# A change to a kernel

A Trainium2 kernel in Tile. Each change is traced through the code before it is run; then its result is given, and at the end why.

## The inputs

From the reference program:

~~~python
D_MODEL = 1024
BATCH = 1
SEQ = 256
DEPTH = 2
CHUNK = 64
EPS = 1e-6
POOL_WINDOWS = (2, 4, 8, 16)
POOL_GROUP = D_MODEL // 4
POOL_WIDTH = 4 * POOL_GROUP
SGU_LEN = 128
SGU_HEAD_DIM = 128
SGU_WIDTH = D_MODEL
SGU_HEADS = SGU_WIDTH // SGU_HEAD_DIM
GLA_HEADS = 4
GLA_KW = D_MODEL // 2
GLA_VW = D_MODEL
GLA_DK = GLA_KW // GLA_HEADS
GLA_DV = GLA_VW // GLA_HEADS
GLA_RANK = 16
GLA_TAU = 16.0
SB_HEAD_DIM = 128
SB_WIDTH = D_MODEL
SB_HEADS = SB_WIDTH // SB_HEAD_DIM
SB_QBLOCK = 128
EVEN_SIZES = (POOL_WIDTH, SGU_WIDTH, SGU_WIDTH, POOL_WIDTH + SGU_WIDTH)
ODD_SIZES = (GLA_KW, GLA_KW, GLA_VW, GLA_RANK, SB_WIDTH, SB_WIDTH, SB_WIDTH, GLA_VW + SB_WIDTH)
EVEN_IN = sum(EVEN_SIZES)
ODD_IN = sum(ODD_SIZES)
EVEN_MIX = POOL_WIDTH + SGU_WIDTH
ODD_MIX = GLA_VW + SB_WIDTH
N_EVEN = (DEPTH + 1) // 2
N_ODD = DEPTH // 2
DEPTH_2 = 1
MIX_WIDTH = D_MODEL
D_CONV = MIX_WIDTH // 2
D_SSM = MIX_WIDTH - D_CONV
CONV_HEAD_DIM = 64
CONV_HEADS = D_CONV // CONV_HEAD_DIM
def setup_inputs(seed=0):
    out = dict(first_inputs(seed))
    for name, value in second_inputs(seed + 1).items():
        if name != "x":
            out[name + "_2"] = value
    return out
def setup_inputs(seed=0):
    import zlib
    import numpy as np
    out = dict(_drawn_inputs(seed))
    spreads = {}
    factors = {'pool_scale': 4.191,
     'sgu_norm_g': 8.0,
     'sgu_b': 3.499,
     'gla_gate_b': 8.0,
     'gla_norm_g': 8.0,
     'ffn1_norm_2': 7.069,
     'lambda_re_2': 64.0,
     'lambda_im_2': 22.832,
     'log_dt_2': 26.8,
     'ssm_b_re_2': 32.608,
     'ssm_b_im_2': 33.008,
     'ssm_c_re_2': 34.808,
     'ssm_c_im_2': 32.248,
     'glu_b_2': 28.426,
     'out_norm_conv_2': 27.477,
     'out_norm_ssm_2': 24.925,
     'ffn2_norm_2': 8.0}
    for name, (base, spread) in spreads.items():
        noise = np.random.default_rng([zlib.crc32(name.encode()), seed]).standard_normal(out[name].shape)
        drawn = base * np.exp(spread * noise) if base else spread * noise
        out[name] = __import__('jax').numpy.asarray(drawn.astype(out[name].dtype))
    for name, factor in factors.items():
        out[name] = (out[name] * factor).astype(out[name].dtype)
    return out
~~~

## The kernel

This version passes the check below. Parts that the changes do not touch are left out, as marked.

~~~python
import math
from collections import deque
from contextlib import ExitStack
from itertools import chain
import numpy as np
import concourse.bass as bass
import concourse.tile as tile
from concourse import mybir
from concourse._compat import with_exitstack
F32 = mybir.dt.float32
F32R = mybir.dt.float32r
U32 = mybir.dt.uint32
# ... lines 13 to 16 left out
D = 1024
T = 256
# ... lines 19 to 22 left out
COLS = {}
_at = 0
for _n, _w in (
    ("c", 8), ("cond", 8),
    ("ada0_sc", 8), ("ada0_sh", 8), ("g0", 8),
    ("ada1_sc", 8), ("ada1_sh", 8), ("g1", 8),
# ... lines 29 to 35 stand in the diff
):
# ... lines 37 to 43 stand in the diff
    return np.ascontiguousarray(w).reshape(-1, 128, 2048)
def _units_out(w):
    k = w.shape[0]
    w = w.reshape(k // 256, 2, 128, 1024).transpose(0, 2, 1, 3)
    return np.ascontiguousarray(w).reshape(-1, 128, 2048)
def _col(v):
    return np.asarray(v).reshape(-1, 128).T
def host_arrays(i):
# ... lines 52 to 54 left out
    a["x"] = i["x"].reshape(2, 128, D)
# ... lines 56 to 58 left out
    a["poolw"] = i["pool_w"][0].reshape(4, 2, 128, 256).transpose(2, 0, 1, 3).reshape(1, 128, 2048)
    w = i["odd_in_w"][0]
    s = w[:, 2064:5136].reshape(D, 3, 2, 512)
    parts = [w[:, 1024:2048], s[:, 0, 0], s[:, 1, 0], w[:, 0:1024], s[:, 2, 0], s[:, 0, 1], s[:, 1, 1], s[:, 2, 1]]
    a["wo"] = _units_in(np.concatenate(parts + [w[:, 5136:]], 1))
    a["wglr"] = w[:, 2048:2064].reshape(8, 128, 16).transpose(1, 0, 2)
    a["gatew"] = i["gla_gate_w"][0]
    a["woo"] = _units_out(i["odd_out_w"][0])
    for n in ("1", "2"):
        wg = i[f"ffn{n}_w_gate_2"][0].reshape(D, NFF, 1, 256)
        wu = i[f"ffn{n}_w_up_2"][0].reshape(D, NFF, 1, 256)
        a[f"wf{n}"] = _units_in(np.concatenate([wg, wu], 2).reshape(D, 2 * DFF))
# ... lines 71 to 74 left out
    a["glu"] = i["glu_w_2"][0].reshape(4, 128, 512).transpose(1, 0, 2).reshape(1, 128, 2048)
    ada = i["ada_w"].reshape(2, D, 3, D)
    wm = i["w_mod_2"][0].reshape(D, 9, D)
# ... lines 78 to 80 left out
    ab = i["ada_b"].reshape(2, 3, D)
    bm = i["b_mod_2"][0].reshape(9, D)
    two = lambda v: np.concatenate([v.T, v.T], 0)
    val = {
        "c": _col(i["c"][0]), "cond": _col(i["cond_2"][0]),
        "ada0_sc": _col(ab[0, 1]), "ada0_sh": _col(ab[0, 0]), "g0": _col(i["norm_g"][0]),
        "ada1_sc": _col(ab[1, 1]), "ada1_sh": _col(ab[1, 0]), "g1": _col(i["norm_g"][1]),
        "m_sh1": _col(bm[0]), "m_sc1": _col(bm[1]), "m_sh2": _col(bm[3]), "m_sc2": _col(bm[4]),
        "m_sh3": _col(bm[6]), "m_sc3": _col(bm[7]),
# ... lines 90 to 96 stand in the diff
        "lre": two(i["lambda_re_2"][0]), "lim": two(i["lambda_im_2"][0]),
        "ldt": np.broadcast_to(i["log_dt_2"][0][None], (128, 32)),
        "sg": np.repeat(np.array([-1.0, 1.0], f), 64)[:, None],
        "nsg": np.repeat(np.array([1.0, -1.0], f), 64)[:, None],
        "one": np.ones((128, 1), f), "mhalf": np.full((128, 2), -0.5, f),
# ... lines 102 to 109 stand in the diff
    a["bc"] = np.stack([np.concatenate([br, bi]), np.concatenate([bi, br]),
                        np.concatenate([cr, ci]), np.concatenate([ci, cr])], 1)
    r = np.arange(128)
    sw = np.zeros((128, 128), f)
    sw[r, (r + 64) % 128] = 1
    cst = [np.eye(128), np.ones((128, 128)), r[:, None] > r[None, :], sw, r[:, None] < r[None, :],
           (r[:, None] <= r[None, :]) & (r[:, None] // 64 == r[None, :] // 64),
           np.tile(np.arange(T) % 64 != 0, (128, 1))]
    a["cst"] = np.ascontiguousarray(np.concatenate([np.asarray(m, f) for m in cst], 1))
    t = np.arange(T)
    pt = np.zeros((4, T, T), f)
    for g, wd in enumerate(WINDOWS):
        cnt = np.minimum(t + 1, wd)
        for tt in range(T):
            pt[g, tt - cnt[tt] + 1:tt + 1, tt] = np.float32(1.0) / np.float32(cnt[tt])
            pt[g, tt, tt] -= 1
    a["pt"] = np.concatenate([pt[:, 0:128, 0:128].transpose(1, 0, 2).reshape(128, 512),
                              pt[:, 128:, 128:].transpose(1, 0, 2).reshape(128, 512)], 1)
    a["pcorner"] = pt[:, 0:128, 128:144].transpose(1, 0, 2)
    return {k: np.ascontiguousarray(v) for k, v in a.items()}
def build(ctx, tc, I, out, dbg=None):
# ... lines 131 to 133 left out
    rawp = pool("rawp", 4)
# ... lines 135 to 137 left out
    yp = pool("yp", 3)
# ... lines 139 to 146 left out
    V, A, P, PE = nc.vector, nc.scalar, nc.gpsimd, nc.tensor
    ctx.enter_context(tc.manual_schedule())
    big = lambda shape, name: bigp.tile(shape, F32, tag="big", name=name)
    t2 = lambda shape, name: tp.tile(shape, F32, tag="t2", name=name)
    aux = lambda shape, name: paux.tile(shape, F32, tag="aux", name=name)
    bank = lambda shape, name: pacc.tile(shape, F32, tag="acc", name=name)
    mmt = lambda shape, name: pmm.tile(shape, F32, tag="mm", name=name)
    tslice = lambda t: slice(t * 128, t * 128 + 128)
    cols = cp.tile([128, NCOLS], F32, name="cols")
    nc.sync.dma_start(cols, I["cols"])
    col = lambda n, j=None, w=1: (
        cols[:, COLS[n][0]:COLS[n][0] + COLS[n][1]] if j is None else cols[:, COLS[n][0] + j:COLS[n][0] + j + w])
    x = [xp.tile([128, D], F32, name=f"x{t}") for t in range(2)]
    cst = cp.tile([128, 6 * 128 + T], F32, name="cst")
    ident, ones, tri, swap, strict, glam = (cst[:, 128 * j:128 * j + 128] for j in range(6))
    cstart = cst[:, 768:768 + T]
    xh = xp.tile([128, 8, T], F32R, name="xh")
    xl = xp.tile([128, 8, T], F32R, name="xl")
    sil = cp.tile([128, 16], F32, name="sil")
    c1, c2 = sil[:, 0:8], sil[:, 8:16]
    def row(n):
        r = bcp.tile([128, D], F32, tag="bc", name=f"row_{n}", bufs=1)
        j = ROWS.index(n)
        nc.sync.dma_start(r, I["rows"][j:j + 1, :].to_broadcast([128, D]))
        return r
    class Clock:
        def __init__(self):
            self.n, self.due = 0, deque()
        def after(self, n, fn):
            self.due.append((self.n + n, fn))
        def run(self):
            later = deque()
            while self.due:
# ... lines 180 to 182 left out
                else:
                    later.append((at, fn))
# ... lines 185 to 190 left out
    after = clock.after
# ... lines 192 to 196 left out
    def silu(dst, src):
        A.activation(dst, src, AF.Silu)
        table[0] = None
    def split(dst_hi, dst_lo, src):
        A.activation(dst_hi, src, AF.Copy)
        V.tensor_tensor(dst_lo, src, dst_hi.bitcast(F32), ALU.subtract)
    class Stream:
# ... lines 204 to 207 left out
        def add(self, kind, src, use=None):
# ... lines 209 to 212 left out
                raw = rawp.tile([128, 2048], F32, tag="raw", name="raw")
# ... lines 214 to 219 left out
        def one(self, defer=None):
            self.load()
            kind, _, use = self.items[self.at]
# ... lines 223 to 253 left out
        def take(self, n):
            while len(self.ready) < n:
                self.one()
            return [self.ready.popleft() for _ in range(n)]
# ... lines 258 to 262 left out
    S = Stream()
    def block(release=0, units=1, mods=True):
        S.done(release)
        clock.run()
        if mods:
            next(side[0], None)
        S.tick(units, mods)
        clock.n += 1
# ... lines 271 to 276 left out
    def mod(kind, b, cv, bias, name, g=None, half=False, early=False):
        st = {}
        def use(u):
            def run(raw):
                if u == 0:
                    if not early:
                        settle(1)
                    st["acc"] = big([128, D], "macc") if early else accp.tile([128, D], F32, tag="acc", name="macc")
                acc = st["acc"]
                for jj in range(2):
                    j = 2 * u + jj
                    src = raw[:, jj * D:(jj + 1) * D]
                    if j == 0:
                        A.activation(acc, src, AF.Copy, scale=cv[:, 0:1])
                    else:
                        V.scalar_tensor_tensor(acc, src, cv[:, j:j + 1], acc, ALU.mult, ALU.add)
                if u == 3:
                    pending.append(final)
                    if not early:
                        after(4, lambda: settle(0 if pending and pending[0] is final else 1))
            return run
        def final():
            acc = st["acc"]
            if kind == "gate":
                G = bcp.tile([128, D], F32, tag="gate", name=f"G_{name}")
                for h in range(2):
                    c = slice(h * 512, h * 512 + 512)
                    ps = aux([128, 512], "pgate")
                    PE.matmul(ps, lhsT=ones, rhs=acc[:, c], start=True, stop=False)
                    for k in range(4):
                        PE.matmul(ps[:, k * 128:k * 128 + 128], lhsT=col(bias, 4 * h + k).to_broadcast([128, 128]),
                                  rhs=ident, start=False, stop=k == 3)
                    A.activation(G[:, c], ps, AF.Copy, scale=0.5 if half else 1.0)
                mods["G_" + name] = G
                return
            ps = aux([128, 8], "pcol")
            for k in range(8):
                PE.matmul(ps[:, k:k + 1], lhsT=acc[:, k * 128:(k + 1) * 128], rhs=ones[:, 0:1], start=True, stop=True)
            v = cp.tile([128, 8], F32, name=f"{kind}_{name}")
            mods[f"{kind}_{name}"] = v
            def add():
                V.tensor_tensor(v, ps, col(bias), ALU.add)
                if kind == "S":
                    V.scalar_tensor_tensor(v, v, 1.0, col(g), ALU.add, ALU.mult)
# ... lines 321 to 324 left out
    def weave(ws, ms, lead=2, trail=8):
        n, m, k = len(ws) - trail, len(ms), 0
        for j, w in enumerate(ws):
# ... lines 328 to 331 left out
    def load_ssm(raw, n, h):
        nc.sync.dma_start(raw, ssm[n][h])
    W = lambda arr, us: [("w", arr[u], None) for u in us]
    chunk_units = lambda arr, cs: W(arr, [2 * c + h for c in cs for h in range(2)])
    for it in mod("S", 0, c1, "ada0_sc", "e", g="g0", early=True) + mod("H", 1, c1, "ada0_sh", "e", early=True):
        S.add(*it)
# ... lines 338 to 347 stand in the diff
            o += chunk_units(wi, [c]) + W(wd, [c - 2])
        return o + W(wd, [NFF - 2, NFF - 1])
    weave(chunk_units(I["we"], range(6)) + [("f", I["poolw"][0], None)] + gate_order(I["we"], 6, I["weo"], EG),
          mod("S", 3, c1, "ada1_sc", "o", g="g1") + mod("H", 4, c1, "ada1_sh", "o")
          + mod("gate", 2, c1, "ada0_g", "e"), lead=4, trail=4)
    weave(chunk_units(I["wo"], range(10)) + gate_order(I["wo"], 10, I["woo"], OG),
          mod("S", 6, c2, "m_sc1", "f1", g="n_f1") + mod("H", 7, c2, "m_sh1", "f1")
          + mod("gate", 5, c1, "ada1_g", "o") + mod("gate", 8, c2, "m_g1", "f1", half=True)
          + mod("S", 9, c2, "m_sc2", "m", g="n_mix") + mod("H", 10, c2, "m_sh2", "m"), lead=6, trail=4)
    weave(ffn_order(I["wf1"], I["wd1"]), mod("gate", 11, c2, "m_g2", "m")
          + mod("S", 12, c2, "m_sc3", "f2", g="n_f2") + mod("H", 13, c2, "m_sh3", "f2"), lead=6, trail=6)
    weave(chunk_units(I["wm"], range(3)), [])
    for n, then in (("dW", chunk_units(I["wm"], [3])), ("dV", [])):
# ... lines 361 to 364 left out
    weave(ffn_order(I["wf2"], I["wd2"]), mod("gate", 14, c2, "m_g3", "f2", half=True), lead=6, trail=6)
    wg = cp.tile([128, 8, 16], F32, name="wglr")
    wgh, wgl = (cp.tile([128, 8, 16], F32R, name=n) for n in ("wglrh", "wglrl"))
    def rstd_of(ss, n):
        w, parts = ss.shape[1], ss.shape[2]
        ms = sp.tile([128, w], F32, tag="ms", name="ms")
        if parts == 2:
# ... lines 372 to 378 left out
    def sumsq(src, ss):
        junk = tp.tile([128, D], F32, tag="xn", name="junk", bufs=1)
        A.activation(junk[:, 0:src.shape[-1]], src, AF.Square, accum_out=ss)
    def new_ss(w=1, parts=1):
        return sp.tile([128, w, parts], F32, tag=f"ss{w}{parts}", name="ss")
    def norm_a(t, ss):
        r = rstd_of(ss, D)
        xn = tp.tile([128, D], F32, tag="xn", name="xn", bufs=1)
        V.tensor_scalar(xn, x[t], r, None, ALU.mult)
        return xn
    def norm_b(xn, alloc=None):
        ps = [(alloc or aux)([128, 4, 128], "pT") for _ in range(2)]
        for k in range(8):
            PE.transpose(ps[k // 4][:, k % 4, :], xn[:, k * 128:(k + 1) * 128], ident)
        return ps
    def norm_c(t, ps, name):
        Sc, H = mods["S_" + name], mods["H_" + name]
        hs = [t2([128, 4, 128], "hT") for _ in range(2)]
        for k in range(4):
            A.activation(hs[0][:, k, :], ps[0][:, k, :], AF.Identity, scale=Sc[:, k:k + 1], bias=H[:, k:k + 1])
            V.tensor_scalar(hs[1][:, k, :], ps[1][:, k, :], Sc[:, 4 + k:5 + k], H[:, 4 + k:5 + k], ALU.mult, ALU.add)
        for hf in range(2):
            split(xh[:, hf * 4:hf * 4 + 4, tslice(t)], xl[:, hf * 4:hf * 4 + 4, tslice(t)], hs[hf])
    def mm3(ps, ah, al, bh, bl, start, stop):
        PE.matmul(ps, lhsT=ah, rhs=bh, start=start, stop=False)
        PE.matmul(ps, lhsT=ah, rhs=bl, start=False, stop=False)
        PE.matmul(ps, lhsT=al, rhs=bh, start=False, stop=stop)
    def tok(us, t, wait=False, mid=None, mods=True, steps=None):
        ps = mmt([128, 512], "ptok")
        ks = [(k, us[k // 4], slice((k % 4) * 512, (k % 4) * 512 + 512)) for k in range(8)]
        if wait:
            for k, (hi, _), c in ks:
                PE.matmul(ps, lhsT=xh[:, k, tslice(t)], rhs=hi[:, c], start=k == 0, stop=False)
                PE.matmul(ps, lhsT=xl[:, k, tslice(t)], rhs=hi[:, c], start=False, stop=False)
            for k, (_, lo), c in ks:
                PE.matmul(ps, lhsT=xh[:, k, tslice(t)], rhs=lo[:, c], start=False, stop=k == 7)
        else:
            for k, (hi, lo), c in ks:
                if steps is not None and k in steps:
                    steps[k]()
                if k == 4 and mid is not None:
                    mid()
                if k == 4 and mid is None and steps is None:
                    S.done(t)
                    S.tick(1, mods)
                mm3(ps, xh[:, k, tslice(t)], xl[:, k, tslice(t)], hi[:, c], lo[:, c], k == 0, k == 7)
        return ps
    class Chan:
        def __init__(self, us, q, wait=False):
            self.ps = mmt([128, 2, T], "pchan")
            self.todo = deque()
            for j in range(2):
                three = [[], [], []]
                for k in range(8):
                    hi, lo = us[k // 4]
                    o = (k % 4) * 512 + (2 * q + j) * 128
                    c = slice(o, o + 128)
                    for n, (a, b) in enumerate(((hi[:, c], xh), (hi[:, c], xl), (lo[:, c], xh))):
                        three[n].append((j, a, b[:, k, :]))
                if wait:
                    order = [m for p in zip(*three[:2]) for m in p] + three[2]
                else:
                    order = [m for p in zip(*three) for m in p]
                self.todo += [(j, a, b, n == 0, n == 23) for n, (j, a, b) in enumerate(order)]
        def run(self, n=16):
            for _ in range(min(3 * n, len(self.todo))):
# ... lines 445 to 447 left out
    def chan(us, q):
        r = Chan(us, q)
        r.run(8)
        S.tick(1)
        return r.run(8)
    def first_two(post, mid=None):
        us = [S.take(2), None]
        post(0, 0, tok(us[0], 0, True))
        block(0, 0, mid is None)
        us[1] = S.take(2)
        post(1, 0, tok(us[1], 0, mid=mid))
        block(0, 0, mid is None)
        for j in range(2):
            post(j, 1, tok(us[j], 1, mods=j == 1 or mid is None))
            block(1, 1, j == 1 or mid is None)
    def by_token(post):
        us = S.take(2)
        for t in range(2):
            post(t, tok(us, t))
            block(t)
    def by_channel(post):
        us = S.take(2)
        for q in range(2):
            post(q, chan(us, q))
            block(2 * q, 1 + q)
    class Out:
        def __init__(self):
            self.acc = [[bank([128, 512], f"acc{t}{h}") for h in range(2)] for t in range(2)]
            self.started = [False, False]
        def unit(self, t, u, yh, yl, last=False):
            hi, lo = u
            for k in range(2):
                for h in range(2):
                    c = slice(k * D + h * 512, k * D + h * 512 + 512)
# ... lines 482 to 491 stand in the diff
                c = slice(h * 512, h * 512 + 512)
                tmp = t2([128, 512], "otmp")
                V.tensor_tensor(tmp, self.acc[t][h], gate[:, c], ALU.mult)
# ... lines 495 to 503 stand in the diff
        def __init__(self, name, pre=None):
            self.name, self.pre, self.ps = name, pre, None
        def a(self, t, ss):
            if self.pre is not None:
                ss = self.pre(t, ss)
            self.xn = norm_a(t, ss)
        def b(self, t):
            norm_c(t, norm_b(self.xn), self.name)
    def tail(op, parts, gname, nxt):
        settle()
        G = mods["G_" + gname]
        n = len(parts)
        los = []
        S.tick(2, False)
        for t in range(2):
            for j, (u, y) in enumerate(parts):
                op.unit(t, u, *y[t], last=j == n - 1)
                if j % 2 == 1 and j < n - 1:
                    block(0, 1 - t, t == 0)
                if t == 1:
                    S.done(1)
                    if j < n - 2:
                        S.tick(1, False)
                    elif j == n - 2:
                        nxt.b(0)
                        S.tick(1, False, los)
            ss = op.finish(t, G)
            for lo in los:
                lo()
            S.free(len(los))
# ... lines 534 to 570 stand in the diff
            for t in range(2):
                nc.sync.dma_start(dbg[n][t], x[t])
    def even(nxt_in, nxt):
        sw = big([128, 8, 128], "sguw")
        nc.sync.dma_start(sw, I["sguw"])
# ... lines 576 to 584 stand in the diff
                ss = new_ss()
                sumsq(v[t], ss[:, 0])
# ... lines 587 to 613 stand in the diff
            pTt = big([128, 4, T], "pT")
            for gg in range(2):
                g = 2 * gp + gg
                ps = bank([128, 2, T], "ppool")
                for ct in range(2):
                    cs = slice(g * 256 + ct * 128, g * 256 + ct * 128 + 128)
                    PE.matmul(ps[:, ct, 0:128], lhsT=a[0][:, cs], rhs=pt[:, 0, g, :], start=True, stop=True)
                    PE.matmul(ps[:, ct, 128:256], lhsT=a[1][:, cs], rhs=pt[:, 1, g, :], start=True, stop=False)
# ... lines 622 to 637 stand in the diff
            def post_a(t, ps):
                A.activation(a[t][:, j * 512:j * 512 + 512], ps, AF.Copy)
                if t == 1:
                    if j == 1:
# ... lines 642 to 649 stand in the diff
        glr = gw[:, 512:768]
        v = [big([128, D], f"gv{t}") for t in range(2)]
        def post_v(j, t, ps):
            A.activation(v[t][:, j * 512:j * 512 + 512], ps, AF.Copy)
        first_two(post_v, nxt_in)
        ps = aux([16, T], "pglr")
        for k in range(8):
            mm3(ps, wgh[:, k, :], wgl[:, k, :], xh[:, k, :], xl[:, k, :], k == 0, k == 7)
        A.activation(glr, ps, AF.Copy)
        sq = [[None, None], [None, None]]
        def post_cm(w, hf):
            def post(q, ps):
                if q == 0:
                    sq[hf][w] = big([128, 4, T], "sqk")
                A.activation(sq[hf][w][:, 2 * q:2 * q + 2, :], ps, AF.Copy)
            return post
        st = {}
        el = sp.tile([128, 4, 4], F32, tag="el", name="el", bufs=1)
        def decay():
            B, l = st["B"], st["l"] = big([128, 4, T], "bcum"), big([128, 4, T], "lsig")
            for hp_ in range(2):
                ps = aux([128, 2, T], "pdec")
                for h in range(2):
                    hh = 2 * hp_ + h
                    PE.matmul(ps[:, h, :], lhsT=gw[:, hh * 128:hh * 128 + 128], rhs=glr, start=True, stop=True)
                    V.tensor_scalar(B[:, hh, :], ps[:, h, :], col("gate_b", hh), None, ALU.add)
            A.activation(l, B, AF.Abs)
            after(1, decay2)
        def decay2():
            B, l = st["B"], st["l"]
            log_exp()
            A.activation(l, l, AF.Exp, scale=-1.0)
# ... lines 682 to 685 left out
            after(1, decay3)
        def decay3():
            B, l = st["B"], st["l"]
            eP = st["q"] = big([128, 4, T], "eP")
            A.activation(eP, B, AF.Exp, scale=1.0 / 16)
            B4 = B.rearrange("p h (n c) -> p (h n) c", c=64)
            l4 = l.rearrange("p h (n c) -> p (h n) c", c=64)
            V.tensor_tensor(l4, B4[:, :, 63:64].to_broadcast([128, 16, 64]), B4, ALU.subtract)
            after(1, decay4)
        def decay4():
            B, l = st["B"], st["l"]
            A.activation(l, l, AF.Exp, scale=1.0 / 16)
            A.activation(B, B, AF.Exp, scale=-1.0 / 16)
            V.tensor_copy(el, st["q"].rearrange("p h (n c) -> p h n c", c=64)[:, :, :, 63])
            st["kb"] = B
        def sq0(q, ps):
            post_cm(0, 0)(q, ps)
            if q == 0:
                after(0, decay)
        by_channel(sq0)
        by_channel(post_cm(1, 0))
        def post_q(p, ps):
            s = slice(2 * p, 2 * p + 2)
            V.scalar_tensor_tensor(st["q"][:, s, :], ps, 128.0 ** -0.5, st["q"][:, s, :], ALU.mult, ALU.mult)
        by_channel(post_q)
        def post_k(p, ps):
            s = slice(2 * p, 2 * p + 2)
            V.tensor_tensor(st["kb"][:, s, :], ps, st["kb"][:, s, :], ALU.mult)
            V.tensor_tensor(st["l"][:, s, :], ps, st["l"][:, s, :], ALU.mult)
            if p == 1:
# ... lines 716 to 722 stand in the diff
            for t in range(2):
                ps = aux([128, 4, 128], "pke")
                for h in range(4):
                    PE.transpose(ps[:, h, :], l[:, h, tslice(t)], ident)
                A.activation(ke[t], ps, AF.Copy)
            for t in range(2):
                ps = bank([128, 4, 128], "patt")
                for h in range(4):
                    PE.matmul(ps[:, h, :], lhsT=kb[:, h, tslice(t)], rhs=q[:, h, tslice(t)], start=True, stop=True)
                for h in range(4):
                    V.copy_predicated(att[:, t, h, :], glam.bitcast(U32), ps[:, h, :])
            after(1, lambda: gla_state(0))
        def gla_state(hp_):
            ke = st["ke"]
            Sx = st["S"] = [t2([128, 2, 256], "state") for _ in range(3)]
            for n in range(3):
                t, po = n // 2, (n % 2) * 64
                ps = aux([128, 2, 256], "pst")
                for j in range(2):
                    h = 2 * hp_ + j
                    PE.matmul(ps[:, j, :], lhsT=ke[t][po:po + 64, h, :], rhs=v[t][po:po + 64, h * 256:h * 256 + 256],
                              start=True, stop=True)
                if n == 0:
                    A.activation(Sx[0], ps, AF.Copy)
                else:
                    for j in range(2):
                        h = 2 * hp_ + j
                        V.scalar_tensor_tensor(Sx[n][:, j, :], Sx[n - 1][:, j, :], el[:, h, n:n + 1], ps[:, j, :],
                                               ALU.mult, ALU.add)
            after(1, lambda: gla_out(hp_))
        def gla_out(hp_):
            q, Sx, att = st["q"], st["S"], st["att"]
            for t in range(2):
                ps = bank([128, 2, 256], "pgo")
                for j in range(2):
                    h = 2 * hp_ + j
# ... lines 759 to 764 left out
                    for n in (2 * t, 2 * t + 1):
                        if n == 0:
                            continue
                        po = (n % 2) * 64
                        PE.matmul(ps[po:po + 64, j, :], lhsT=q[:, h, n * 64:n * 64 + 64], rhs=Sx[n - 1][:, j, :],
                                  start=False, stop=True)
                ss = new_ss(2)
                for j in range(2):
                    sumsq(ps[:, j, :], ss[:, j])
# ... lines 774 to 788 stand in the diff
        def sb_z(i):
            hf, h = i // 4, i % 4
            z = aux([128, 384], "pz")
            qT, kT = sq[hf][0][:, h, :], sq[hf][1][:, h, :]
            PE.matmul(z[:, 0:256], lhsT=kT[:, 0:128], rhs=qT, start=True, stop=True)
            PE.matmul(z[:, 256:384], lhsT=kT[:, 128:256], rhs=qT[:, 128:256], start=True, stop=True)
            l = yp.tile([128, 384], F32, tag="yh", name="sbl")
            log_exp()
            A.activation(l, z, AF.Abs, scale=sc)
            A.activation(l, l, AF.Exp, scale=-1.0)
            A.activation(l, l, AF.Ln, bias=1.0)
            lb = yp.tile([128, 384], F32, tag="yl", name="sblb")
            V.tensor_scalar(lb, z, sc, 0.0, ALU.mult, ALU.min)
            V.tensor_tensor(lb, lb, l, ALU.subtract)
            V.scalar_tensor_tensor(l, z, -sc, lb, ALU.mult, ALU.add)
            V.tensor_tensor(diag(l), diag(l), strict2, ALU.mult)
            hd[i] = (lb, l)
        def sb_after(i):
            lb, lm = hd[i]
            pa = aux([128, 384], "paft")
            PE.matmul(pa[:, 0:256], lhsT=tri, rhs=lm[:, 0:256], start=True, stop=False)
            PE.matmul(pa[:, 128:256], lhsT=ones, rhs=lm[:, 256:384], start=False, stop=True)
            PE.matmul(pa[:, 256:384], lhsT=tri, rhs=lm[:, 256:384], start=True, stop=True)
            V.tensor_tensor(lb, lb, pa, ALU.add)
            log_exp()
            A.activation(lb, lb, AF.Exp)
            V.tensor_tensor(diag(lb), diag(lb), strict2, ALU.mult)
        def sb_out(i):
# ... lines 817 to 831 stand in the diff
            for fn, i in zip((sb_out, sb_after, sb_z), plan.popleft()):
                if i is not None:
                    fn(i)
            if plan:
                after(1, sb)
        def post_sv(hf):
            def post(t, ps):
                if t == 0:
                    sv[hf] = big([128, 2, 512], "sv")
                    if hf == 0:
                        after(0, sb)
                A.activation(sv[hf][:, t, :], ps, AF.Copy)
            return post
        by_token(post_sv(0))
# ... lines 846 to 855 stand in the diff
            ys[c] = [yp.tile([128, 2, T], F32R, tag=g, name=g) for g in ("yh", "yl")]
            return ys[c]
        def up_t(c, t, ps):
            if t == 0:
                parts_of(c)
            h, l = ys[c]
# ... lines 862 to 868 stand in the diff
                silu(y, ps)
                return
            y = st["y"]
            h, l = parts_of(c)
            V.tensor_tensor(y, y, ps, ALU.mult)
            split(h, l, y)
        first_two(up_t, nxt_in)
        op = Out()
        part = lambda c, t: [v[:, :, tslice(t)] for v in ys[c]]
        for c in range(2, NFF):
            by_channel(lambda q, ps: up_c(c, q, ps))
# ... lines 880 to 886 stand in the diff
    C1, C2 = 6.28125, 0.0019350051879882812
    C3 = 2.0 * math.pi - C1 - C2
    MAGIC = 12582912.0
    G = 32
    def reduce(E, dst, src, tmp):
        E.tensor_scalar(tmp, src, 1.0 / (2.0 * math.pi), MAGIC, ALU.mult, ALU.add)
        E.tensor_scalar(tmp, tmp, MAGIC, None, ALU.subtract)
        for j, c in enumerate((C1, C2, C3)):
            if E is P:
# ... lines 896 to 901 left out
    def ssm_first():
        keep, work = big([128, D], "par"), big([128, D], "parw")
        at = [0]
# ... lines 905 to 910 left out
        dt, a, ea, em, th, ph, tm, s1, s2, oc, co, nr, den = (tile_s() for _ in range(13))
        ssm["tq"] = tile_s()
        log_exp()
        A.activation(dt, col("ldt"), AF.Exp)
        mul(a, col("lre"), dt)
        mul(th, col("lim"), dt)
        A.activation(ea, a, AF.Exp)
        A.activation(r8, a, AF.Exp, scale=8.0)
        yield
        reduce(P, ph, th, tm)
        mul(den, col("lre"), col("lre"))
        mul(tm, col("lim"), col("lim"))
# ... lines 923 to 925 left out
        A.activation(em, a, AF.Tanh, scale=0.5)
        A.activation(s1, ph, AF.Sin)
        A.activation(s2, ph, AF.Sin, scale=0.5)
# ... lines 929 to 940 left out
        for m in (1, 2, 4):
            bc = lambda v: v[:, m:m + 1, :].to_broadcast([128, m, G])
            lo, hi = slice(1, 1 + m), slice(1 + m, 1 + 2 * m)
# ... lines 944 to 955 left out
        mul(fr, nr, col("lre"))
        mul(tm, ni, col("lim"))
        P.tensor_tensor(fr, fr, tm, ALU.add)
        mul(fi, ni, col("lre"))
        mul(tm, nr, col("lim"))
        P.tensor_tensor(fi, fi, tm, ALU.subtract)
        P.tensor_scalar(fi, fi, col("sg"), None, ALU.mult)
        mul(fr, fr, den)
        mul(fis, fi, den)
        P.tensor_scalar(pi, pi, col("sg"), None, ALU.mult)
# ... lines 966 to 974 left out
        for h in range(2):
            C_, S_, tmp = (t2([128, 16, 32], n) for n in ("rotC", "rotS", "rotT"))
            V.tensor_tensor(S_, t8[:, h * 16:h * 16 + 16].unsqueeze(2).to_broadcast([128, 16, 32]),
                            kio.unsqueeze(1).to_broadcast([128, 16, 32]), ALU.mult)
# ... lines 979 to 981 left out
            A.activation(tmp, C_, AF.Sin, scale=0.5)
# ... lines 983 to 1045 left out
    def ssm_out():
# ... lines 1047 to 1055 left out
        last = None
# ... lines 1057 to 1094 left out
    def mixer(nxt_in, nxt):
        C_, S_, R = ssm["C"], ssm["S"], ssm["R"]
        f2 = lambda v: v.rearrange("p g k -> p (g k)")
        hs = lambda h: slice(h * 16, h * 16 + 16)
# ... lines 1099 to 1146 left out
        us = S.take(2)
# ... lines 1148 to 1162 left out
        ps = tok(ub, 1, steps={1: turn_1, 3: u_chunks, 6: u_steps})
# ... lines 1164 to 1229 left out
        c0, c1 = Chan(uc, 0), Chan(uc, 1)
# ... lines 1231 to 1250 left out
        def scaled(p, src, g, h_, l_):
            for j in range(2):
                A.activation(h_[p][:, j, :], src[:, 2 * p + j, :], AF.Copy, scale=g[:, 2 * p + j:2 * p + j + 1])
            def low():
                for j in range(2):
                    ct = 2 * p + j
# ... lines 1257 to 1259 left out
        def conv(p, ps):
            s = slice(2 * p, 2 * p + 2)
            V.tensor_tensor(cc[:, s, :], ps, cc[:, s, :], ALU.mult)
            yc = t2([128, 2, T], "yc")
# ... lines 1264 to 1267 left out
            for j in range(2):
                ct = 2 * p + j
# ... lines 1270 to 1289 left out
        def unit(acc, t, u, k, h_, l_, mid=None):
            hi, lo = u
            for kk in range(2):
                for h in range(2):
                    c = slice(kk * D + h * 512, kk * D + h * 512 + 512)
                    ct = 2 * k + kk
                    mm3(acc[h], h_[k][:, kk, tslice(t)], l_[k][:, kk, tslice(t)], hi[:, c], lo[:, c], ct == 0, ct == 3)
                if kk == 0 and mid is not None:
                    mid()
# ... lines 1299 to 1311 left out
        def gelu(p):
            s = slice(2 * p, 2 * p + 2)
            for j in range(2):
                ct = 2 * p + j
# ... lines 1316 to 1323 left out
            gh[p], gl[p] = (bigp.tile([128, 2, T], F32R, tag="big", name=n) for n in ("gh", "gl"))
# ... lines 1325 to 1347 left out
        mh, ml = ([yp.tile([128, 2, T], F32R, tag=g, name=g) for _ in range(2)] for g in ("yh", "yl"))
# ... lines 1349 to 1368 left out
        mh2, ml2 = ([bigp.tile([128, 2, T], F32R, tag="big", name=n) for _ in range(2)] for n in ("mh", "ml"))
        for p in range(2):
            ps = mmt([128, 2, T], "pglu")
            for j in range(2):
                ct = 2 * p + j
# ... lines 1374 to 1377 left out
            for j in range(2):
                ct = 2 * p + j
# ... lines 1380 to 1393 left out
        add = finish_conv(0)
# ... lines 1395 to 1404 left out
        add = finish_conv(1)
# ... lines 1406 to 1447 left out
    for add in adds:
# ... lines 1449 to 1460 left out
    def final_g(t, ss):
# ... lines 1462 to 1485 left out
    for _ in side[0]:
# ... lines 1487 to 1501 left out
    I = {
        k: nc.dram_tensor(f"in_{k}_dram", v.shape, mybir.dt.from_np(v.dtype), kind="ExternalInput").ap()
        for k, v in host.items()
    }
# ... lines 1506 to 1510 left out
~~~

## The check

Each version is built for the chip and then run in the instruction-level simulator with its race detector on. The run must end, and the outputs must be finite and agree with the reference within bounds. A version can fail by a data race, a semaphore race, a deadlock, NaN or inf, wrong values, a read of memory that it has not written, or a refusal by the build. The simulator fills memory that was never written with NaN and refuses most reads of bytes that still belong to an earlier tile. Tile gives a tile its slot at its first write; tiles of one tag take their slots in the order in which the code first writes them, while other ready work may be reordered; a deadlock over slots is found when the kernel is built.

## Change 1, to the kernel above

~~~diff
--- before.py
+++ after.py
@@ -29,7 +29,7 @@
     ("m_sh1", 8), ("m_sc1", 8), ("m_sh2", 8), ("m_sc2", 8), ("m_sh3", 8), ("m_sc3", 8),
     ("n_f1", 8), ("n_mix", 8), ("n_f2", 8),
     ("ada0_g", 8), ("ada1_g", 8), ("m_g1", 8), ("m_g2", 8), ("m_g3", 8),
-    ("gate_b", 4), ("sgu_b", 8),
+    ("gate_b", 4), ("gla_g", 8), ("sgu_g", 8), ("pool_s", 8),
     ("conv_w", 12), ("on_conv", 4), ("on_ssm", 4), ("ssm_d", 4), ("glu_b", 4),
     ("lre", 32), ("lim", 32), ("ldt", 32),
     ("sg", 1), ("nsg", 1), ("one", 1), ("mhalf", 2),
@@ -37,7 +37,7 @@
     COLS[_n] = (_at, _w)
     _at += _w
 NCOLS = _at
-ROWS = ["pool_scale", "sgu_g", "gla_g", "final_g", "final_2"]
+ROWS = ["sgu_b", "final_g", "final_2"]
 def _units_in(w):
     k, n = w.shape
     w = w.reshape(k // 512, 4, 128, n // 512, 512).transpose(3, 0, 2, 1, 4)
@@ -90,7 +90,7 @@
         "n_f1": _col(i["ffn1_norm_2"][0]), "n_mix": _col(i["mix_norm_2"][0]), "n_f2": _col(i["ffn2_norm_2"][0]),
         "ada0_g": _col(ab[0, 2]), "ada1_g": _col(ab[1, 2]),
         "m_g1": _col(bm[2]), "m_g2": _col(bm[5]), "m_g3": _col(bm[8]),
-        "gate_b": _col(i["gla_gate_b"][0]), "sgu_b": i["sgu_b"][0].T,
+        "gate_b": _col(i["gla_gate_b"][0]), "gla_g": _col(i["gla_norm_g"][0]), "sgu_g": _col(i["sgu_norm_g"][0]), "pool_s": _col(i["pool_scale"][0]),
         "conv_w": i["conv_w_2"][0].reshape(3, 4, 128).transpose(2, 0, 1).reshape(128, 12),
         "on_conv": _col(i["out_norm_conv_2"][0]), "on_ssm": _col(i["out_norm_ssm_2"][0]),
         "ssm_d": _col(i["ssm_d_2"][0]), "glu_b": _col(i["glu_b_2"][0]),
@@ -102,8 +102,7 @@
     }
     a["cols"] = np.ascontiguousarray(np.concatenate([val[n].astype(f, copy=False) for n in COLS], 1))
     a["rows"] = np.stack([
-        i["pool_scale"][0], i["sgu_norm_g"][0],
-        i["gla_norm_g"][0].reshape(D), i["final_g"], i["final_norm_2"]])
+        i["sgu_b"][0].reshape(D), i["final_g"], i["final_norm_2"]])
     a["sguw"] = i["sgu_w"][0].transpose(2, 0, 1)
     br, bi = (i[f"ssm_b_{n}_2"][0].transpose(1, 0, 2).reshape(64, 512) for n in ("re", "im"))
     cr, ci = (i[f"ssm_c_{n}_2"][0].transpose(2, 0, 1).reshape(64, 512) for n in ("re", "im"))
@@ -338,10 +337,8 @@
     EG = (2, 3, 0, 1)
     OG = (2, 0, 1, 3)
     def gate_order(win, c0, wout, order):
-        o = chunk_units(win, [c0 + order[0], c0 + order[1]])
-        for j in range(2):
-            o += chunk_units(wout, [order[j]]) + chunk_units(win, [c0 + order[j + 2]])
-        return o + chunk_units(wout, [order[2], order[3]])
+        ins, outs = ([chunk_units(w, [c + j]) for j in order] for w, c in ((win, c0), (wout, 0)))
+        return ins[0] + ins[1] + outs[0] + ins[2] + outs[1] + ins[3] + outs[2] + outs[3]
     def ffn_order(wi, wd):
         o = chunk_units(wi, [0, 1])
         for c in range(2, NFF):
@@ -482,10 +479,6 @@
                     mm3(self.acc[t][h], yh[:, k, :], yl[:, k, :], hi[:, c], lo[:, c], not self.started[t] and k == 0,
                         last and k == 1)
             self.started[t] = True
-        def mm(self, t, us, yh, yl, last=False):
-            for j, u in enumerate(us):
-                k = slice(2 * j, 2 * j + 2)
-                self.unit(t, u, yh[:, k, :], yl[:, k, :], last=last and j == len(us) - 1)
         def finish(self, t, gate):
             ss = new_ss(1, 2)
             for h in range(2):
@@ -495,9 +488,9 @@
                 V.tensor_tensor(x[t][:, c], x[t][:, c], tmp, ALU.add)
                 sumsq(x[t][:, c], ss[:, :, h])
             return ss
-    def y_split(y, n, yh, yl):
-        ps = aux([128, n, 128], "pyT")
-        for k in range(n):
+    def y_split(y, yh, yl):
+        ps = aux([128, 2, 128], "pyT")
+        for k in range(2):
             PE.transpose(ps[:, k, :], y[:, k * 128:(k + 1) * 128], ident)
         split(yh, yl, ps)
     class Next:
@@ -534,37 +527,31 @@
             nxt.a(t, ss)
             block(0, t, False)
     def gated(order, mix, gname, nxt, begin=None):
-        ys = {}
-        def gate_chunk(c):
-            us = S.take(2)
-            y_ = ys[c] = []
+        ys, us = [], [None]
+        def gate(n):
+            q = n % 2
+            if q == 0:
+                us[0] = S.take(2)
+            ps = chan(us[0], q)
+            y = t2([128, 2, T], "y")
+            silu(y, ps)
+            V.tensor_tensor(y, y, mix(order[n // 2], q), ALU.mult)
+            ys.append([yp.tile([128, 2, T], F32R, tag=g, name=g) for g in ("yh", "yl")])
+            split(*ys[n], y)
+            block(2 * q, 1 + q)
+        part = lambda n, t: [v[:, :, tslice(t)] for v in ys[n]]
+        for n in range(3):
+            gate(n)
+            if n == 1 and begin is not None:
+                begin()
+        op = Out()
+        for n in range(3, 8):
+            u = S.take(1)[0]
             for t in range(2):
-                ps = tok(us, t)
-                y = t2([128, 512], "y")
-                silu(y, ps)
-                V.tensor_tensor(y, y, mix(c, t), ALU.mult)
-                h, l = (yp.tile([128, 4, 128], F32R, tag=g, name=g) for g in ("yh", "yl"))
-                y_.append((h, l))
-                after(1, lambda y=y, h=h, l=l: y_split(y, 4, h, l))
+                op.unit(t, u, *part(n - 3, t))
                 block(t)
-        op = None
-        gate_chunk(order[0])
-        if begin is not None:
-            begin()
-        gate_chunk(order[1])
-        for j in range(2):
-            us = S.take(2)
-            if op is None:
-                op = Out()
-            for t in range(2):
-                op.mm(t, us, *ys[order[j]][t])
-                block(2 * t, 1 + t)
-            gate_chunk(order[j + 2])
-        parts = []
-        for c in order[2:]:
-            for j, u in enumerate(S.take(2)):
-                k = slice(2 * j, 2 * j + 2)
-                parts.append((u, [(h[:, k, :], l[:, k, :]) for h, l in ys[c]]))
+            gate(n)
+        parts = [(S.take(1)[0], [part(n, t) for t in range(2)]) for n in range(5, 8)]
         tail(op, parts, gname, nxt)
     def show(n):
         if dbg is not None:
@@ -576,9 +563,9 @@
         P.affine_select(sw, sw, pattern=[[0, 8], [1, 128]], compare_op=ALU.is_ge, fill=0.0, base=0,
                         channel_multiplier=-1)
         v = [big([128, D], f"v{t}") for t in range(2)]
-        sg = row("sgu_g")
+        sb = row("sgu_b").rearrange("p (h s) -> p h s", s=128)
         def vnorm(t, r):
-            V.scalar_tensor_tensor(v[t], v[t], r, sg, ALU.mult, ALU.mult)
+            V.tensor_scalar(v[t], v[t], r, None, ALU.mult)
         def post_v(j, t, ps):
             A.activation(v[t][:, j * 512:j * 512 + 512], ps, AF.Copy)
             if j == 1:
@@ -587,27 +574,29 @@
                 r = rstd_of(ss, D)
                 after(1, lambda: vnorm(t, r))
         first_two(post_v, nxt_in)
-        u = [big([128, D], f"u{t}") for t in range(2)]
+        u = [big([128, 4, T], f"u{j}") for j in range(2)]
         pt = big([128, 2, 4, 128], "pt")
         nc.sync.dma_start(pt, I["pt"].rearrange("p (t g s) -> p t g s", t=2, g=4))
         pc = cp.tile([128, 4, 16], F32, name="pcorner")
         nc.sync.dma_start(pc, I["pcorner"])
-        def sgu(j, t):
-            ps = aux([128, 4, 128], "psgu")
-            for h in range(4):
-                hh = j * 4 + h
-                PE.matmul(ps[:, h, :], lhsT=sw[:, hh, :], rhs=v[t][:, hh * 128:hh * 128 + 128], start=True, stop=True)
-            for h in range(4):
-                hh = j * 4 + h
-                uu = u[t][:, hh * 128:hh * 128 + 128]
-                V.scalar_tensor_tensor(uu, ps[:, h, :], col("sgu_b", hh), uu, ALU.add, ALU.mult)
+        def sgu(j, q):
+            ps = aux([128, 2, T], "psgu")
+            z = t2([128, 2, T], "z")
+            for h in range(2):
+                hh = 4 * j + 2 * q + h
+                for t in range(2):
+                    PE.matmul(ps[:, h, tslice(t)], lhsT=v[t][:, hh * 128:hh * 128 + 128], rhs=sw[:, hh, :], start=True,
+                              stop=True)
+                V.scalar_tensor_tensor(z[:, h, :].rearrange("p (t s) -> p t s", t=2),
+                                       ps[:, h, :].rearrange("p (t s) -> p t s", t=2), col("sgu_g", hh),
+                                       sb[:, hh:hh + 1, :].to_broadcast([128, 2, 128]), ALU.mult, ALU.add)
+            s_ = slice(2 * q, 2 * q + 2)
+            V.tensor_tensor(u[j][:, s_, :], u[j][:, s_, :], z, ALU.mult)
         for j in range(2):
-            def post_u(t, ps):
-                A.activation(u[t][:, j * 512:j * 512 + 512], ps, AF.Copy)
-                after(1, lambda j=j: sgu(j, t))
-            by_token(post_u)
-            if j == 0:
-                psc = row("pool_scale")
+            def post_u(q, ps):
+                A.activation(u[j][:, 2 * q:2 * q + 2, :], ps, AF.Copy)
+                after(1, lambda j=j: sgu(j, q))
+            by_channel(post_u)
         a = [big([128, D], f"a{t}") for t in range(2)]
         st = {}
         def pool1(gp):
@@ -622,16 +611,19 @@
                     PE.matmul(ps[:, ct, 128:144], lhsT=a[0][:, cs], rhs=pc[:, g, :], start=False, stop=True)
                 A.activation(pTt[:, gg * 2:gg * 2 + 2, :], ps, AF.Copy)
             after(1, lambda: pool2(gp, pTt))
+        ya = [None, None]
         def pool2(gp, pTt):
             pw = st["pw"].rearrange("p (g k d) -> p g k d", g=4, k=2)
-            for t in range(2):
-                ps = bank([128, 2, 256], "pya")
-                for gg in range(2):
+            ya[gp] = big([128, 4, T], "ya")
+            for gg in range(2):
+                ps = bank([128, 2, T], "pya")
+                for dt in range(2):
                     for ct in range(2):
-                        PE.matmul(ps[:, gg, :], lhsT=pTt[:, gg * 2 + ct, tslice(t)], rhs=pw[:, 2 * gp + gg, ct, :],
-                                  start=ct == 0, stop=ct == 1)
-                c = slice(gp * 512, gp * 512 + 512)
-                V.tensor_tensor(a[t][:, c], ps.rearrange("p g d -> p (g d)"), psc[:, c], ALU.mult)
+                        PE.matmul(ps[:, dt, :], lhsT=pw[:, 2 * gp + gg, ct, dt * 128:dt * 128 + 128],
+                                  rhs=pTt[:, gg * 2 + ct, :], start=ct == 0, stop=ct == 1)
+                for dt in range(2):
+                    k = 2 * gg + dt
+                    A.activation(ya[gp][:, k, :], ps[:, dt, :], AF.Copy, scale=col("pool_s", 4 * gp + k))
             if gp == 1:
                 S.free(1)
         for j in range(2):
@@ -642,8 +634,7 @@
                         st["pw"] = S.take(1)[0]
                     after(1, lambda j=j: pool1(j))
             by_token(post_a)
-        mix = lambda c, t: (a if c < 2 else u)[t][:, (c % 2) * 512:(c % 2) * 512 + 512]
-        gated(EG, mix, "e", nxt)
+        gated(EG, lambda c, q: (ya + u)[c][:, 2 * q:2 * q + 2, :], "e", nxt)
     def odd(nxt_in, nxt):
         gw = bcp.tile([16, 768], F32, tag="bc", name="gatew", bufs=1)
         nc.sync.dma_start(gw[:, 0:512], I["gatew"])
@@ -716,7 +707,6 @@
                 att = st["att"] = big([128, 2, 4, 128], "att")
                 P.memset(att, 0.0)
                 after(1, gla_att)
-        gg = row("gla_g")
         def gla_att():
             q, kb, l, att = st["q"], st["kb"], st["l"], st["att"]
             ke = st["ke"] = [yp.tile([128, 4, 128], F32, tag=n, name="ke") for n in ("yh", "yl")]
@@ -774,15 +764,26 @@
                 r = rstd_of(ss, 256)
                 def out_(t=t, ps=ps, r=r):
                     for j in range(2):
-                        h = 2 * hp_ + j
-                        c = slice(h * 256, h * 256 + 256)
-                        V.scalar_tensor_tensor(v[t][:, c], ps[:, j, :], r[:, j:j + 1], gg[:, c], ALU.mult, ALU.mult)
+                        c = slice((2 * hp_ + j) * 256, (2 * hp_ + j) * 256 + 256)
+                        V.tensor_scalar(v[t][:, c], ps[:, j, :], r[:, j:j + 1], None, ALU.mult)
                 after(1, out_)
+            after(2, lambda: gla_turn(hp_))
             if hp_ == 0:
                 gla_state(1)
+        yc = [None, None]
+        def gla_turn(hp_):
+            ps = [aux([128, 2, T], "pyT") for _ in range(2)]
+            for t in range(2):
+                for k in range(4):
+                    PE.transpose(ps[k // 2][:, k % 2, tslice(t)], v[t][:, (4 * hp_ + k) * 128:(4 * hp_ + k + 1) * 128],
+                                 ident)
+            yc[hp_] = [v[q][:, hp_ * 512:hp_ * 512 + 512].rearrange("p (k s) -> p k s", s=T) for q in range(2)]
+            for k in range(4):
+                A.activation(yc[hp_][k // 2][:, k % 2, :], ps[k // 2][:, k % 2, :], AF.Copy,
+                             scale=col("gla_g", 4 * hp_ + k))
         by_channel(post_k)
         sc = 128.0 ** -0.5
-        sv = [None, None]
+        sv, yd = [None, None], [None, None]
         po, hd = [None, None], {}
         diag = lambda y: y.rearrange("p (a c) -> p a c", c=128)[:, 0:3:2, :]
         strict2 = strict.unsqueeze(1).to_broadcast([128, 2, 128])
@@ -817,15 +818,15 @@
             hf, h = i // 4, i % 4
             lb = hd.pop(i)[0]
             if h == 0:
-                po[hf] = [bank([128, 4, 128], f"psb{t}") for t in range(2)]
+                po[hf] = [bank([128, 2, T], f"psb{q}") for q in range(2)]
             hs = slice(h * 128, h * 128 + 128)
-            p0, p1 = po[hf]
-            PE.matmul(p0[:, h, :], lhsT=lb[:, 0:128], rhs=sv[hf][:, 0, hs], start=True, stop=True)
-            PE.matmul(p1[:, h, :], lhsT=lb[:, 128:256], rhs=sv[hf][:, 0, hs], start=True, stop=False)
-            PE.matmul(p1[:, h, :], lhsT=lb[:, 256:384], rhs=sv[hf][:, 1, hs], start=False, stop=True)
+            p = po[hf][h // 2][:, h % 2, :]
+            PE.matmul(p, lhsT=sv[hf][:, 0, hs], rhs=lb[:, 0:256], start=True, stop=False)
+            PE.matmul(p[:, 128:256], lhsT=sv[hf][:, 1, hs], rhs=lb[:, 256:384], start=False, stop=True)
             if h == 3:
-                for t in range(2):
-                    A.activation(sv[hf][:, t, :], po[hf][t].rearrange("p h d -> p (h d)"), AF.Copy)
+                yd[hf] = sv[hf].rearrange("p t (k s) -> p (t k) s", s=T)
+                for q in range(2):
+                    A.activation(yd[hf][:, 2 * q:2 * q + 2, :], po[hf][q], AF.Copy)
         plan = deque([(None, None, 0), (None, 0, 1), (0, 1, 2), (1, 2, 3), (2, 3, None), (3, None, 4),
                       (None, 4, 5), (4, 5, 6), (5, 6, 7), (6, 7, None), (7, None, None)])
         def sb():
@@ -846,10 +847,9 @@
         by_channel(post_cm(0, 1))
         by_channel(post_cm(1, 1))
         by_token(post_sv(1))
-        mix = lambda c, t: v[t][:, c * 512:c * 512 + 512] if c < 2 else sv[c - 2][:, t, :]
         def begin():
             side[0] = ssm_in()
-        gated(OG, mix, "o", nxt, begin)
+        gated(OG, lambda c, q: yc[c][q] if c < 2 else yd[c - 2][:, 2 * q:2 * q + 2, :], "o", nxt, begin)
     def ffn(gname, nxt_in, nxt):
         ys, st = {}, {}
         def parts_of(c):
@@ -862,7 +862,7 @@
             y = t2([128, 256], "y")
             silu(y, ps[:, 0:256])
             V.tensor_tensor(y, y, ps[:, 256:512], ALU.mult)
-            after(1, lambda: y_split(y, 2, h[:, :, tslice(t)], l[:, :, tslice(t)]))
+            after(1, lambda: y_split(y, h[:, :, tslice(t)], l[:, :, tslice(t)]))
         def up_c(c, q, ps):
             if q == 0:
                 y = st["y"] = t2([128, 2, T], "y")
@@ -880,7 +880,7 @@
             if c < NFF - 1:
                 us = S.take(1)
                 for t in range(2):
-                    op.mm(t, us, *part(c - 2, t))
+                    op.unit(t, us[0], *part(c - 2, t))
                     block(t)
         parts = [(S.take(1)[0], [part(c, t) for t in range(2)]) for c in range(NFF - 3, NFF)]
         tail(op, parts, gname, nxt)
~~~

### Trace

1. The diff in order.
- `cols`: `sgu_b` (8) leaves; `gla_g`, `sgu_g`, `pool_s` (8 each) enter. `rows` now holds `sgu_b`, `final_g`, `final_2`.
- `gate_order` is rewritten. `Out.mm` goes. `y_split` is fixed at two blocks.
- `gated` works by channel in eight half chunks, with `ys` in tags `yh`/`yl` (3 slots), `y` in `t2`, banks `mm` and `acc`.
- `even`: `sb` row in tag `bc`, `u` as [128,4,T], `sgu` transposed, `ya` in `big`, scale from `pool_s`.
- `odd`: the `gla_g` row goes; `gla_turn` adds two `aux` banks and `yc` aliases `v`. `sb_out` gives [128,2,T] banks and `yd` aliases `sv`.
- `ffn` calls `op.unit` directly.

2. Columns. `val[n] for n in COLS` follows the new names, and each is present in `val`. `_col` gives [128,8], column m holding channels 128m..128m+127. `gla_norm_g` holds D numbers (the old code reshaped it to D), so `_col` fits. `NCOLS` grows by 16, or 64 bytes per partition. The old `i["sgu_b"][0].T` was [position, head], so `reshape(D)` puts head hh, position s at hh*128+s. `sb` with `s=128` reads exactly that.

3. `gate_order`. Old: ins0, ins1, outs0, ins2, outs1, ins3, outs2, outs3. New is the same list. Takes: gates 0 and 1 use ins0; gate 2 takes ins1; n=3 takes outs0[0]; n=4 outs0[1], then gate 4 takes ins2; n=5 outs1[0]; n=6 outs1[1], then ins3; n=7 outs2[0]; the three tail parts take outs2[1], outs3[0], outs3[1]. Units 0..4 pair with `part(n - 3)`, the tail with parts 5, 6, 7. Every unit meets its own channels.

4. Unit release. Gate pairs release 2, unit loops release 1, so the totals match. At n=3 three units are held (two of ins1, one of outs0). The old tail held four units at once, so the pool covers three. `Stream` is mostly left out; how `done` picks what it frees is not shown.

5. `sgu` values. `lhsT=v[t][:, head]`, `rhs=sw[:, hh, :]` gives out[c, s_out] = sum over s_in of v[s_in,c]*sw[s_in,s_out], the old product transposed. Gain was per channel and factors out of the sum: ps*`sgu_g`+`sb`, broadcast over the two token blocks, times `u`. hh = 4j+2q+h matches slot 2q+h of `u[j]`. Each `start=True` clears the bits of the bank, but the earlier groups there are finished and the Trainium skill's PSUM page says data stay.
Is `v[1]` normalised in time? `post_v(1,1)` queues `vnorm(1)` for the next block, the first `u` block; `sgu(0,0)`, queued before that block with 1, runs one block later. Closed.

6. Pool. `pool1(0)` runs at the third `a` block, `pool2(0)` at the fourth, with `st["pw"]` set before it. `pool1(1)` runs in gate 0's block, `pool2(1)` in gate 1's. out[d,t] = sum pw[c,d]*pTt[c,t]; scale column 4gp+2gg+dt is the right channel block. `ya[0]` is first needed at n=4 since EG is (2,3,0,1), and `(ya + u)[c]` is evaluated per call. `Out` banks are first written at n=3, after `pya` is evacuated.

7. `big` slots in `even`. At the first `pT`: u0, u1, pt, a0, a1, pT = 6. With `ya[0]` 7; at the second `pT` 7 again. At `ya[1]`: u1, ya0, pT, ya1 = 4. In `odd`, v0, v1, two `sqk`, B, l, eP, att, `sv` need nine around the first `sv`, unless writes wait. No new peak.

8. `gla`. Count b1 as the first `sv` block. `gla_att` b1, state b2, `gla_out(0)` b3, `out_` and `gla_out(1)` b4, `gla_turn(0)` and the second `out_` pair b5, `gla_turn(1)` b6. `gla_turn(0)` touches columns 0:512; heads 2, 3 use 512:1024. All eight transposes read both `v[t]` before any copy writes `v[q]`, and those are tracked accesses of the same tiles. Two live `aux` banks are also what `norm_b` uses. `yc[hp_][q][:, k%2, :]` is channel block 4hp+2q+k%2, as the gate wants.

9. `sb_out`. `lb[:, 0:256]` is keys 0:128 by queries 0:256; `sv[hf][:, 0, hs]` as stationary gives [d, query]. The second matmul adds keys 128:256 to queries 128:256, where the first set the bits. Head h lands in bank h//2, half h%2. The copies into `yd` start only at h==3, after all reads of `sv`. `"p t (k s) -> p (t k) s"` of [2,512] gives 4 by 256 without gaps.

10. When are `yd` and `yc` read? `sb` plan entry p runs at b(p+1). `yd[0]` is set at entry 5, b6; gate 0 follows b8. `yd[1]` is set at entry 10, b11, gate 2's block; it is read at n=6. `Out` first writes at n=3, after the `psb` banks are copied out.

11. Do `yh`/`yl` fit in 3 slots while `sb` is unfinished? First writes in `yl`: lb4, lb5, lb6, ys0, lb7 (b9), ys1, ys2. ys0 needs lb4, read at b8: free. lb7 needs lb5, read by `sb_out(5)` earlier in b9. ys1 is split before b10, yet lb6 is last read by `sb_out(6)` in b10. So this first write waits for a later line. Likewise ys2 waits for `sb_out(7)` in b11. The old code split later through `after(1, ...)` and had no such wait.

12. Is that a cycle? `sb_out(6)` is TensorE work needing lb6 (finished on VectorE in b9, ahead of the waiting split), `sv[1]` and bank `psb1`, whose predecessors were copied at b6. It needs nothing of ys1. `sb_out(7)` needs lb7, finished in b10 ahead of split 2; gate 2's matmuls before it need `xh`, weights and an `mm` bank freed by `silu` on ScalarE. No edge returns to the split, so each wait ends. `yh` is easier: l6 and l7 are last read in `sb_after` at b9 and b10.

13. Steady state of `ys`. At n=3 both units read ys0 before gate 3 writes the fourth tile; at n=7 ys4 is read before ys7. The tail holds 5, 6, 7: exactly three.

14. Side work. `begin()` still comes after two blocks, but `gated` now has 3+5*3 = 18 blocks against 12, so `ssm_in` advances further while `v` lives. Its body and the `big` count are left out; no printed line shows a conflict.

15. `bc`. The `sb` row is last read by `sgu(1,1)`, before `odd` writes `gatew`. Removing the `gla_g` and `pool_scale` rows only shortens the chain. `y_split` callers printed use two blocks.

16. Weighing. Values and indices agree everywhere. The riskiest new access is the split into `ys[1]` low, waiting on lb6; it closes with `sb_out(6)`'s matmuls, which depend on nothing behind it. What remains is the unseen stream and side generator. The forecast is a pass, with a slot deadlock as the main alternative.

Verdict before the run: it passes the check (chance of passing: 75 in 100).

### Result

The version passed the check.

## Why change 1 passed

A near version deadlocked:

~~~text
DeadlockException: Deadlock detected!
Tile raw_1696 (needed by I-1697, InstDMACopy from kernel.py::216) is waiting for a slot of tag 'raw' (without tag= or offset=, a tile's tag is its name) of pool 'rawp' (bufs=4); all of that tag's slots are held by raw_1497, raw_1503, raw_1557, raw_1563.
Tile yh_1688 (needed by I-1690, InstActivation from kernel.py::200) is waiting for a slot of tag 'yh' (without tag= or offset=, a tile's tag is its name) of pool 'yp' (bufs=3); all of that tag's slots are held by yh_1433, yh_1489, yh_1617.
If the tiles on a line above must be live at the same time, raise bufs= for their tag or give some of them another tag.
[cut]
~~~

From that version to this one (the hunks that bear on the fault; 9 others are left out):

~~~diff
--- before.py
+++ after.py
@@ -338,8 +338,6 @@
     OG = (2, 0, 1, 3)
     def gate_order(win, c0, wout, order):
-        o = chunk_units(win, [c0 + order[0], c0 + order[1]])
-        for j in range(2):
-            o += chunk_units(wout, [order[j]]) + chunk_units(win, [c0 + order[j + 2]])
-        return o + chunk_units(wout, [order[2], order[3]])
+        ins, outs = ([chunk_units(w, [c + j]) for j in order] for w, c in ((win, c0), (wout, 0)))
+        return ins[0] + ins[1] + outs[0] + ins[2] + outs[1] + ins[3] + outs[2] + outs[3]
     def ffn_order(wi, wd):
         o = chunk_units(wi, [0, 1])
@@ -530,43 +527,30 @@
             nxt.a(t, ss)
             block(0, t, False)
-    def gated(order, mix_t, mix_c, gname, nxt, begin=None):
-        ys = {}
-        def new():
-            return [yp.tile([128, 2, T], F32R, tag=g, name=g) for g in ("yh", "yl")]
-        def gate_chunk(c):
-            if c in mix_t:
-                ys[c] = [new(), new()]
-                def post(t, ps):
-                    y = t2([128, 512], "y")
-                    silu(y, ps)
-                    V.tensor_tensor(y, y, mix_t[c](t), ALU.mult)
-                    after(1, lambda: y_split(y, 4, [h[:, :, tslice(t)] for h, _ in ys[c]],
-                                             [l[:, :, tslice(t)] for _, l in ys[c]]))
-                by_token(post)
-            else:
-                ys[c] = []
-                def post(q, ps):
-                    y = t2([128, 2, T], "y")
-                    silu(y, ps)
-                    V.tensor_tensor(y, y, mix_c[c](q), ALU.mult)
-                    ys[c].append(new())
-                    split(*ys[c][q], y)
-                by_channel(post)
-        op = None
-        part = lambda c, q, t: [v[:, :, tslice(t)] for v in ys[c][q]]
-        gate_chunk(order[0])
-        if begin is not None:
-            begin()
-        gate_chunk(order[1])
-        for j in range(2):
-            us = S.take(2)
-            if op is None:
-                op = Out()
+    def gated(order, mix, gname, nxt, begin=None):
+        ys, us = [], [None]
+        def gate(n):
+            q = n % 2
+            if q == 0:
+                us[0] = S.take(2)
+            ps = chan(us[0], q)
+            y = t2([128, 2, T], "y")
+            silu(y, ps)
+            V.tensor_tensor(y, y, mix(order[n // 2], q), ALU.mult)
+            ys.append([yp.tile([128, 2, T], F32R, tag=g, name=g) for g in ("yh", "yl")])
+            split(*ys[n], y)
+            block(2 * q, 1 + q)
+        part = lambda n, t: [v[:, :, tslice(t)] for v in ys[n]]
+        for n in range(3):
+            gate(n)
+            if n == 1 and begin is not None:
+                begin()
+        op = Out()
+        for n in range(3, 8):
+            u = S.take(1)[0]
             for t in range(2):
-                for q in range(2):
-                    op.unit(t, us[q], *part(order[j], q, t))
-                block(2 * t, 1 + t)
-            gate_chunk(order[j + 2])
-        parts = [(u, [part(c, q, t) for t in range(2)]) for c in order[2:] for q, u in enumerate(S.take(2))]
+                op.unit(t, u, *part(n - 3, t))
+                block(t)
+            gate(n)
+        parts = [(S.take(1)[0], [part(n, t) for t in range(2)]) for n in range(5, 8)]
         tail(op, parts, gname, nxt)
     def show(n):
@@ -651,5 +635,5 @@
                     after(1, lambda j=j: pool1(j))
             by_token(post_a)
-        gated(EG, {}, {c: (lambda q, c=c: (ya + u)[c][:, 2 * q:2 * q + 2, :]) for c in range(4)}, "e", nxt)
+        gated(EG, lambda c, q: (ya + u)[c][:, 2 * q:2 * q + 2, :], "e", nxt)
     def odd(nxt_in, nxt):
         gw = bcp.tile([16, 768], F32, tag="bc", name="gatew", bufs=1)
~~~

The place that could break is tag `yh`/`yl` in pool `yp`, with 3 slots. Each `gate(n)` writes a full-width pair at once with `split(*ys[n], y)`. Three gates fill the slots. The loop then issues `op.unit(t, u, *part(n - 3, t))` for both tokens before `gate(n)`, so the fourth pair follows the last reads of the first. The tail holds exactly pairs 5, 6 and 7.

The near version ran `gate_chunk(order[2])` and `gate_chunk(order[3])`, two pairs each, before the output units of the tail read any of them. The message shows `yh_1688` waiting behind `yh_1433`, `yh_1489` and `yh_1617`: a fourth live tile. Tile number and writer I-1690 lie close together, which fits the immediate channel split, likely in `even`. The release needs output matmuls coded later, whose weights come through `raw`; that tag is full too. Which edge closes the cycle through the left-out `Stream` lines is likely the conversion work queued behind the waiting split; the message does not name it.

The old kernel also made four tiles, but per token, and `after(1, ...)` delayed the fourth split until after the output matmuls for token 0 had read the first tile.

The deciding rule, from the message and the check: a tile takes its slot at its first write, and a tag has only `bufs` slots.

On a chip. No chip run of this version is shown, and a pass in the simulator leaves that open.

The trace in hindsight. The forecast was right. Step 13 decided it: three pairs, reads of `ys0` before the fourth write, three in the tail. Step 3 supports it with the weight order. The recount of step 11 (`lb6` read by `sb_out(6)` in b10, after the split of `ys1`) and of step 14 (18 blocks against 12) holds. The pass settles the open doubts of steps 4 and 14 about the left-out stream and `ssm_in` for this build only; both had rested on left-out lines. The wait on `lb6` in steps 11 and 12 also ended, as argued there.

To carry over. When a tile is widened so that one slot spans both tokens, and its write moves from a delayed callback to the spot, count the tiles first written before the code reaches the oldest one's last read, and compare that with `bufs`.
